# A change to a kernel

A Trainium2 kernel in Tile for eight cores. Each change is traced through the code before it is run; then its result is given, and at the end why.

## The inputs

From the reference program:

~~~python
D_MODEL = 2048
BATCH = 1
SEQ = 512
DEPTH = 1
A_HEADS = 6
A_DK = 128
A_DV = 128
A_CHUNK = 64
B_HEADS = 6
B_DH = 128
B_LATENT = 256
IDX_HEADS = 16
IDX_DIM = 64
TOPK_MAX = 256
Q_BLOCK = 128
C_GROUPS = 4
C_DIM = 128
C_CHUNK = 128
REL_BUCKETS = 32
REL_MAX_DIST = 128
D_FF = 5632
CONV_W = 3
EPS = 1e-6
A_WK = A_HEADS * A_DK
A_WV = A_HEADS * A_DV
B_W = B_HEADS * B_DH
C_W = C_GROUPS * C_DIM
D_MIX = A_WV + B_W + C_W
IN_SIZES = (A_WK, A_WK, A_WV, A_WV, B_W, B_LATENT, IDX_HEADS * IDX_DIM, IDX_DIM, IDX_HEADS, 2 * C_W)
D_IN = A_WK * 2 + A_WV * 2 + B_W + B_LATENT + IDX_HEADS * IDX_DIM + IDX_DIM + IDX_HEADS + 2 * C_W
kernel_name = "hymba_style_hgrn2_dsa_gmlp_trunk"
_first_inputs = setup_float32
_narrow_inputs = setup_float32
~~~

The reference program's inputs, by name, type and shape, before any split over the cores:

~~~text
x: bfloat16 [1, 512, 2048]
norm_mix: bfloat16 [1, 2048]
w_in: bfloat16 [1, 2048, 6224]
lower_bounds: bfloat16 [1, 768]
a_out_gain: bfloat16 [1, 128]
kv_gain: bfloat16 [1, 256]
w_uk: bfloat16 [1, 6, 256, 128]
w_uv: bfloat16 [1, 6, 256, 128]
rel_bias: bfloat16 [32, 6]
gmlp_w: bfloat16 [1, 4, 128, 128]
gmlp_b: bfloat16 [1, 4, 128]
w_out: bfloat16 [1, 2048, 2048]
norm_ffn: bfloat16 [1, 2048]
w_up: bfloat16 [1, 2048, 11264]
conv_w: bfloat16 [1, 3, 11264]
conv_b: bfloat16 [1, 11264]
w_down: bfloat16 [1, 5632, 2048]
norm_final: bfloat16 [2048]
~~~

## The kernel

This version passes the check below. Parts that the changes do not touch are left out, as marked.

~~~python
import math
import ml_dtypes
import numpy as np
import concourse.bass as bass
from concourse import mybir
from concourse.kernels.custom_comms.mesh import (
    tile_mesh_allgather_device,
    tile_mesh_alltoall_device,
)
A = mybir.AluOpType
F = mybir.ActivationFunctionType
BF = mybir.dt.bfloat16
F32 = mybir.dt.float32
FR = mybir.dt.float32r
U16 = mybir.dt.uint16
RG = [list(range(8))]
ALL = ("core_a", "core_b", "hbm")
EPS = 1e-6
NEG = -1e30
def input_shard_spec():
    return {
        "w_out": (None, None, ALL),
        "w_down": (None, ALL, None),
        "norm_ffn": (None, ALL),
        "norm_final": (ALL,),
        "gmlp_w": (None, ("core_a", "core_b"), None, None),
        "gmlp_b": (None, ("core_a", "core_b"), None),
    }
# ... lines 29 to 43 left out
def kernel(tc, ins, outs):
    nc = tc.nc
    V, S, G, PE, SP = nc.vector, nc.scalar, nc.gpsimd, nc.tensor, nc.sync
# ... lines 47 to 68 left out
    NC = consts.shape[1]
# ... lines 70 to 77 left out
    scr = nc.dram_tensor("toep", [7 * 1024], BF)
    NOSYNC = mybir.DependencyInfo(mybir.DependencyClass.NoSync, mybir.DependencyReason.DATA)
    SYNC = mybir.DependencyInfo(mybir.DependencyClass.Sync, mybir.DependencyReason.DATA)
    with tc.sbuf_pool(name="per", bufs=1) as per, tc.psum_pool(name="ps", bufs=1) as psp:
        def mk(pool):
            def f(shape, dt, name, bufs=None, tag=None):
                kw = {}
                if bufs:
                    kw["bufs"] = bufs
                if tag:
                    kw["tag"] = tag
                return pool.tile(shape, dt, name=name, **kw)
            return f
        P = mk(per)
        queue = []
        def ld(out_, in_, depth=3, after=None, order=True):
            i = SP.dma_start(out=out_, in_=in_)
            if order and queue:
                tc.add_manual_dep(i.ins, queue[-1].ins.name, NOSYNC, reason="order")
            if depth and len(queue) >= depth:
                tc.add_manual_dep(i.ins, queue[-depth].ins.name, SYNC, reason="pace")
            if after is not None:
                tc.add_manual_dep(i.ins, after.ins.name, SYNC, reason="pace")
            queue.append(i)
        def mm(name="mm"):
            return psp.tile([128, 512], F32, name=name, tag="mm", bufs=6)
        def trb(shape=(128, 2, 512), dt=BF):
            return psp.tile(list(shape), dt, name="trb", tag="tr", bufs=2)
        def ag(out_, in_, pat, stream):
            tile_mesh_allgather_device(tc, out_, in_, pat, replica_groups=RG, stream=stream)
        cst = P([128, NC], BF, "cst_sb")
        S.dma_start(out=cst[:, 0:128], in_=c_dram[:, 0:128])
# ... lines 110 to 117 left out
        V.memset(half[:], -0.5)
        epsc = P([128, 1], F32, "epsc")
        V.memset(epsc[:], EPS)
        wout = P([128, 16, 256], BF, "wout")
        wupA = P([128, 2, 8, 512], BF, "wupA")
# ... lines 123 to 126 left out
        gfp = P([128, 2], F32, "gfp")
        gfin = P([128, 256], F32, "gfin")
        cw = P([128, 12, 4], F32, "cw")
        with tc.sbuf_pool(name="p1", bufs=1) as p1:
            Q = mk(p1)
            def W4(shape, name, dt=BF):
                return Q(shape, dt, name, tag="w4", bufs=8)
            def T2(name, dt=F32):
                return Q([128, 512], dt, name, tag="t2", bufs=6)
            def T1(name):
                return Q([128, 512], BF, name, tag="t1", bufs=4)
            wz = T1("wz")
            V.memset(wz[:], 0.0)
            wj = T1("wj")
            S.activation(wj[:], wz[:], F.Square)
            wm = mm("wm")
            for i in range(9):
# ... lines 144 to 153 left out
            def ldx(c):
                ld(xs[c][:], xr[:, :, c * 512:(c + 1) * 512], 0)
# ... lines 156 to 164 left out
            def ldA(j, after=None):
                off = pid * 128 + c6 * pid * 256 + c6 * 768 + (768 * j - c6 * (640 * j))
                off = off.with_bounds(min_val=0, max_val=3840)
                wA[j] = W4([128, 16, 128], f"wA{j}")
                for q in range(2):
                    ld(wA[j][:, 8 * q:8 * q + 8], win[:, 8 * q:8 * q + 8, bass.ds(off, 128)], after=after if q == 0 else None)
# ... lines 171 to 184 left out
            iqr = Q([128, 8, 64], FR, "iqr")
            order = tc.manual_schedule(engines={mybir.EngineType.PE})
            order.__enter__()
            xg = {}
            tps = {}
            def tpose(c, kk):
                tps[c, kk] = trb()
                for k2 in range(2):
                    for t in range(4):
                        PE.transpose(tps[c, kk][:, k2, t * 128:t * 128 + 128],
                                     xs[c][:, t, (kk * 2 + k2) * 128:(kk * 2 + k2 + 1) * 128], idb)
            def tevac(c, kk):
                tp = tps[c, kk]
                if kk == 0:
                    xg[c] = Q([128, 4, 512], FR, f"xg{c}", tag="w8", bufs=2)
                for k2 in range(2):
                    kl = kk * 2 + k2
                    k = c * 4 + kl
                    if kk == 0:
                        S.activation(xg[c][:, kl, :], tp[:, k2, :], F.Copy, scale=gk[:, k:k + 1])
                    else:
                        V.tensor_scalar(xg[c][:, kl, :], tp[:, k2, :], gk[:, k:k + 1], None, op0=A.mult)
            def tposes(c, kk):
                tpose(c, kk)
                tevac(c, kk)
            def iqmm(c, kk):
                for kl in (kk * 2, kk * 2 + 1):
                    k = c * 4 + kl
                    PE.matmul(iq_ps[:], lhsT=widr[:, k, 0:128], rhs=xg[c][:, kl, :], start=k == 0, stop=k == 15)
# ... lines 214 to 223 left out
            def xcopies(c):
                V.tensor_copy(xm[:, c * 4:c * 4 + 4, :], xg[c][:, :, bass.ds(pid * 64, 64)])
                if c < 3:
                    i = G.tensor_copy(xT[c][:, 0:2, :], xg[c][:, 0:2, :])
                    tc.add_manual_dep(i.ins, wcast.ins.name, NOSYNC, reason="order")
                    S.copy(xT[c][:, 2, :], xg[c][:, 2, :])
                    V.tensor_copy(xT[c][:, 3, :], xg[c][:, 3, :])
            def ikmm(c):
                for k in range(c * 4, c * 4 + 4):
                    PE.matmul(ik_ps[0:64, 0:80], lhsT=xm[:, k, :], rhs=widr[:, k, 128:208], start=k == 0, stop=k == 15)
# ... lines 234 to 246 left out
            for i in range(4):
                S.activation(T1("jk4")[0:64, :], xmy[:, i * 512:i * 512 + 512], F.Square, accum_out=ss4[0:64, i:i + 1])
            rstd = Q([128, 1], F32, "rstd")
            V.tensor_reduce(rstd[0:64, :], ss4[0:64, :], mybir.AxisListType.X, A.add)
            V.tensor_copy(rstd[64:128, :], rstd[0:64, :])
            V.tensor_scalar(rstd[:], rstd[:], 1.0 / 2048, EPS, op0=A.mult, op1=A.add)
            ipow = G.tensor_tensor(rstd[:], rstd[:], half[:, 0:1], A.pow)
            dg = Q([64, 64], F32, "dg")
# ... lines 255 to 280 left out
            ld(wckv[:, 0:8], win[:, 0:8, 3840:4096], 0)
            bias = Q([128, 3, 512], BF, "bias")
            vis = Q([128, 512], BF, "vis")
            for h in range(2):
# ... lines 285 to 298 left out
            ikT = Q([128, 8, 64], FR, "ikT")
            ag(ikT[:], ag1s[:], "R p f -> S p R f", "a")
            rss = Q([128, 64], F32, "rss")
            gate = V.tensor_copy(rss[:], tp2[:])
            rsb = Q([128, 512], F32, "rsb")
            ag(rsb[:].rearrange("p (a b) -> p a b", a=8), rss[:], "R p f -> S p R f", "c")
            V.tensor_copy(xT[3][:, 0:2, :], xg[3][:, 0:2, :])
            S.copy(xT[3][:, 2:4, :], xg[3][:, 2:4, :])
# ... lines 307 to 313 left out
            tc.add_manual_dep(i.ins, ipow.ins.name, NOSYNC, reason="order")
            def proj_mm(j, t=None, k0=0, k1=16):
                t = t or mm("pj")
                for k in range(k0, k1):
                    PE.matmul(t[:], lhsT=wA[j][:, k, :], rhs=xT[k // 4][:, k % 4, :], start=k == 0, stop=k == 15)
                return t
            def proj_evac(t, dst):
                raw = T2("raw")
                S.copy(raw[:], t[:])
                return G.tensor_tensor(dst, raw[:], rsb[:], A.mult)
            def proj(j, dst):
                proj_evac(proj_mm(j), dst)
# ... lines 326 to 331 left out
            tc.no_sync_barrier()
            order2 = tc.manual_schedule(engines={mybir.EngineType.DVE})
            order2.__enter__()
            V.tensor_copy(bd[0:64, :, 0:64], iqr[0:64])
# ... lines 336 to 338 left out
            def relmm(r):
                rps[r] = mm("rp")
                PE.matmul(rps[r][:], lhsT=bd[:, r, :], rhs=ikT[:], start=True, stop=True)
            for r in range(3):
                relmm(r)
            for r in range(8):
# ... lines 345 to 351 left out
                if r + 3 < 8:
                    relmm(r + 3)
                PE.matmul(sc_ps[:], lhsT=W2[:, r, :], rhs=rl[:], start=r == 0, stop=False)
            PE.matmul(sc_ps[:], lhsT=idb, rhs=vis[:], start=False, stop=True)
            wk = Q([128, 256], F32, "wk")
            V.tensor_copy(wk[0:64, :], sc_ps[0:64, 0:256])
# ... lines 358 to 371 left out
            V.tensor_tensor(oth[:], oth[:], srt[:], A.min)
            V.tensor_reduce(thr[:], oth[:], mybir.AxisListType.X, A.max)
            madd = Q([128, 512], BF, "madd")
            last = V.tensor_scalar(madd[:], sc[:], thr[:], NEG, op0=A.is_lt, op1=A.mult)
# ... lines 376 to 381 left out
            for h in range(2):
                off = (pid * -64 + (448 + 1024 * h)).with_bounds(min_val=1024 * h, max_val=1024 * h + 448)
                ld(bias[h * 64:h * 64 + 64, :, :], bass.AP(scr, off, [[1, 64], [2048, 3], [1, 512]]), 0)
            def sld(out, in_):
                tc.add_manual_dep(SP.dma_start(out=out, in_=in_).ins, queue[-1].ins.name, NOSYNC, reason="order")
# ... lines 387 to 397 left out
            ldA(3)
            mskc = Q([128, 6, 32], U16, "mskc")
            sld(out=mskc[:], in_=m_dram[:, :].rearrange("p (a b) -> p a b", a=6))
            gw = Q([128, 128], BF, "gw")
# ... lines 402 to 405 left out
            sld(out=gb[:], in_=ins["gmlp_b"][0])
            G.dma_start(out=gfin[:], in_=ins["norm_final"][:].partition_broadcast(128))
            bqb = Q([128, 16, 208], BF, "bqb", tag="wx")[:].rearrange("p a b -> p (a b)")
            bqs = bqb[:, 0:1536].rearrange("p (j n) -> p j n", j=3)
# ... lines 410 to 419 left out
            S.activation(ab[:], fF, F.Abs)
            S.activation(ab[:], ab[:], F.Exp, scale=-1.0)
            lf = T2("lf")
            G.tensor_scalar(lf[:], fF, -1.0, 0.0, op0=A.mult, op1=A.max)
            S.activation(ab[:], ab[:], F.Ln, bias=1.0)
            lfr = Q([128, 512], FR, "lfr", tag="t2", bufs=6)
            G.tensor_tensor(lfr[:], lf[:], ab[:], A.add)
            q_ps = proj_mm(0)
            ckf = Q([64, 256], F32, "ckf")
            S.activation(ckf[:], ck_ps[0:64, 0:256], F.Copy, scale=rstd[0:64, :])
            css = Q([64, 1], F32, "css")
            S.activation(T1("cj")[0:64, 0:256], ckf[:], F.Square, accum_out=css[:])
            G.tensor_tensor(ckf[:], ckf[:], kvg[0:64, :], A.mult)
            G.tensor_scalar(css[:], css[:], 1.0 / 256, EPS, op0=A.mult, op1=A.add)
            G.tensor_tensor(css[:], css[:], half[0:64, 0:1], A.pow)
            cks = Q([128, 384], BF, "cks")
            S.activation(cks[0:64, 0:256], ckf[:], F.Copy, scale=css[:])
            S.activation(cks[64:128, 0:256], ckf[:], F.Copy, scale=css[:])
            S.copy(bqs[:, 1, :], fF)
            kt = T2("kt")
            S.activation(kt[:], fF, F.Tanh, scale=-0.5)
            kk_ = Q([128, 512], BF, "kk_")
            G.tensor_scalar(kk_[:], kt[:], 0.5, 0.5, op0=A.mult, op1=A.add)
            proj_evac(q_ps, bqs[:, 0, :])
            i_ps = proj_mm(2, None, 0, 12)
# ... lines 445 to 448 left out
            ckr = Q([128, 8, 384], BF, "ckr")
            ag(ckr[:], cks[:], "R p f -> S p R f", "a")
            ctok = Q([128, 4, 256], BF, "ctok")
            cT = ckr[:, :, 256:384]
# ... lines 453 to 460 left out
            th = T2("th")
            S.activation(th[:], fQ, F.Tanh, scale=0.5)
            proj_mm(2, i_ps, 12, 16)
            iev = proj_evac(i_ps, bqs[:, 2, :])
# ... lines 465 to 467 left out
            tc.add_manual_dep(i.ins, iev.ins.name, NOSYNC, reason="order")
            G.tensor_tensor(sq[:], th[:], fQ, A.add)
            ld(wuv, wuv_d, after=iev)
            ld(xcol[:], xr[:, :, bass.ds(pid * 256, 256)])
# ... lines 472 to 481 left out
            for gu in range(2):
                src = ins["conv_w"][0, :, bass.ds(pid * 704 + 5632 * gu, 704)]
                sld(out=cwr[gu * 4:gu * 4 + 3, :], in_=src)
                sld(out=cwr[gu * 4 + 3:gu * 4 + 4, :], in_=ins["conv_b"][:, bass.ds(pid * 704 + 5632 * gu, 704)])
            def expo(terms):
                ps = mm("ex")
                jobs = [(c, cc_, m) for c in range(4) for cc_, m in terms(c)]
                for n, (c, src_c, m) in enumerate(jobs):
                    PE.matmul(ps[:, c * 128:c * 128 + 128], lhsT=lfT[:, src_c, :], rhs=m,
                              start=n == 0, stop=n == len(jobs) - 1, skip_group_check=True)
                e = T1("lve")
                S.activation(e[:], ps[:], F.Exp, scale=-1.0)
                return e
            def prod(e, h, g1, g2):
                T = Q([128, 512], BF, "lvT", bufs=3)
                v = lambda t: t[:].rearrange("p (b two h) -> p b two h", two=2, h=h)
                ev, Tv = v(e), v(T)
                i1 = g1.tensor_tensor(Tv[:, :, 0, :], ev[:, :, 0, :], v(kk_)[:, :, 0, :], A.mult)
                i2 = g2.tensor_tensor(Tv[:, :, 1, :], ev[:, :, 1, :], v(sq)[:, :, 1, :], A.mult)
                if g2 is V:
                    tc.add_manual_dep(i1.ins, last.ins.name, NOSYNC, reason="order")
                    tc.add_manual_dep(i2.ins, last.ins.name, NOSYNC, reason="order")
                return T
# ... lines 505 to 509 left out
            D = [None]
            def s256(T):
                ps = mm("lv")
                for s in range(2):
                    PE.matmul(ps[:, s * 256:s * 256 + 256], lhsT=T[:, s * 128:s * 128 + 128], rhs=T[:, 256:512], start=True, stop=True)
                S.copy(at3[:].rearrange("p a b -> p (a b)"), ps[:])
            def s128(T):
                ps = mm("lv")
                for s in range(2):
                    PE.matmul(ps[:, s * 128:s * 128 + 128], lhsT=T[:, s * 256:s * 256 + 128], rhs=T[:, s * 256 + 128:s * 256 + 256], start=True, stop=True)
                S.copy(at2[:].rearrange("p a b -> p (a b)"), ps[:, 0:256])
            def sblk(h):
                def f(T):
                    if h == 64:
                        D[0] = mm("D")
                        PE.matmul(D[0][:], lhsT=zerb, rhs=T[:], start=True, stop=False, skip_group_check=True)
                    for c in range(4):
                        for b in range(0, 128, 2 * h):
                            o = c * 128 + b
                            PE.matmul(D[0][b:b + h, o + h:o + 2 * h], lhsT=T[:, o:o + h], rhs=T[:, o + h:o + 2 * h],
                                      start=False, stop=True, skip_group_check=True)
                    if h == 32:
                        S.copy(at[:].rearrange("p a b -> p (a b)"), D[0][:])
                return f
            def ssub(n, a_, b_):
                ps = mm("lv")
                for c in range(4):
                    for j in range(4):
                        o = c * 128 + j * 32
                        PE.matmul(ps[32 * j:32 * j + 32, c * 32:c * 32 + 32], lhsT=a_[:, o:o + 32], rhs=b_[:, o:o + 32],
                                  start=True, stop=True, skip_group_check=True)
                V.copy_predicated(atc[:], mskc[:, n, :].unsqueeze(1).to_broadcast([128, 4, 32]),
                                  ps[:, 0:128].rearrange("p (a b) -> p a b", a=4))
# ... lines 543 to 551 left out
            def ex(i):
                es[i] = expo(steps[i][0])
            def pr(k, g1=None, g2=None):
                Ts[k] = prod(es[k], steps[k][1], g1 or V, g2 or V)
            def st(k):
                steps[k][2](Ts[k])
# ... lines 558 to 560 left out
            def cunit(j):
                t = mm("cj")
                for k in range(16):
                    PE.matmul(t[:, 0:256], lhsT=wc[j][:, k, :], rhs=xT[k // 4][:, k % 4, bass.ds(hsel * 256, 256)], start=k == 0, stop=k == 15)
                w_ = T2(f"cu{j}")
                f, f2 = w_[:, 0:256], w_[:, 256:512]
                i = V.tensor_tensor(f, t[:, 0:256], rsb[:, bass.ds(hsel * 256, 256)], A.mult)
                tc.add_manual_dep(i.ins, last.ins.name, NOSYNC, reason="order")
                gef[j] = (f, f2)
            def cact(j):
                f, f2 = gef[j]
                i = S.activation(f2, f, F.Square, scale=math.sqrt(0.044715))
                tc.add_manual_dep(i.ins, iql.ins.name, NOSYNC, reason="order")
                i = V.scalar_tensor_tensor(f2, f2, 1.0, f, op0=A.add, op1=A.mult)
                tc.add_manual_dep(i.ins, nmi[1 - j].ins.name, NOSYNC, reason="order")
                S.activation(f2, f2, F.Tanh, scale=math.sqrt(2.0 / math.pi))
                V.scalar_tensor_tensor(f2, f2, 1.0, f, op0=A.add, op1=A.mult)
                ge[j] = f2
            pes = {}
            nmi = []
            def logits(p):
                t = mm("lg")
                for c in range(2):
                    PE.matmul(t[:], lhsT=ql[:, c, 2 * p:2 * p + 2, :].rearrange("p a b -> p (a b)"),
                              rhs=cT[:, :, c * 64:c * 64 + 64], start=c == 0, stop=False)
                PE.matmul(t[:], lhsT=flip, rhs=bias[:, p, :], start=False, stop=True)
                nm = Q([128, 1], F32, "nm", bufs=2)
                nmi.append(V.tensor_reduce(nm[:], t[:], mybir.AxisListType.X, A.max, negate=True))
                pe = Q([128, 512], BF, "pe", bufs=3)
                sm = Q([128, 1], F32, "sm", bufs=2)
                S.activation(pe[:], t[:], F.Exp, bias=nm[:], accum_out=sm[:])
                V.reciprocal(sm[:], sm[:])
                V.tensor_scalar(pe[:], pe[:], sm[:], None, op0=A.mult)
                pes[p] = pe
            def ptr(p):
                tp = trb((128, 4, 128), BF)
                for st_ in range(4):
                    PE.transpose(tp[:, st_, :], pes[p][:, st_ * 128:st_ * 128 + 128], idb)
                (V.tensor_copy if p % 2 else S.copy)(pT[:, :, p * 128:p * 128 + 128], tp[:])
# ... lines 600 to 602 left out
            def gpart(n):
                g_ps[0] = proj_mm(3, g_ps[0], 4 * n, 4 * n + 4)
                if n == 3:
                    V.tensor_tensor(fG, g_ps[0][:], rsb[:], A.mult)
                    S.activation(th2[:], fG, F.Tanh, scale=0.5)
            th2 = T2("th2")
            ex(0)
# ... lines 610 to 612 left out
            for p in range(3):
                (G if p else V).tensor_tensor(bias[:, p, :], bias[:, p, :], madd[:], A.add)
            for h in range(0, 6, 3):
                tp = trb((128, 3, 2, 128), BF)
# ... lines 617 to 634 left out
            for c in range(2):
                t = mm("ql")
                for h in range(6):
                    PE.matmul(t[:, h * 64:h * 64 + 64], lhsT=ukT[:, h, c, :], rhs=bqr[:, h % 3, 6 + h // 3, :], start=True, stop=True)
                iql = S.activation(ql[:, c].rearrange("p a b -> p (a b)"), t[:, 0:384], F.Copy, scale=128.0 ** -0.5)
            ex(3)
            st(0)
# ... lines 642 to 664 left out
            rv = Q([128, 2], F32, "rv")
            V.tensor_scalar(rv[:], mv[:, :, 1], 4 * EPS, None, op0=A.add)
            G.tensor_tensor(rv[:], rv[:], half[:, 0:2], A.pow)
            cunit(0)
            for n in range(2):
                V.tensor_scalar(vn[:, n, :], tp[:, n, :], mv[:, n, 0:1], rv[:, n:n + 1], op0=A.subtract, op1=A.mult)
            pr(5)
            ex(6)
# ... lines 673 to 686 left out
            for n in range(2):
                PE.matmul(mx[:, n * 128:n * 128 + 128], lhsT=vn[:, n, :], rhs=gwT[:], start=n == 0, stop=False, skip_group_check=True)
                PE.matmul(mx[:, n * 128:n * 128 + 128], lhsT=onesb[0:1, :], rhs=gb[:], start=False, stop=n == 1, skip_group_check=True)
            oC = Q([128, 256], BF, "oC")
            V.scalar_tensor_tensor(oC[:], mx[:, 0:256], 0.5, ge[0], op0=A.mult, op1=A.mult)
            ag(mixC[:], oC[:], "R p f -> S p R f", "d")
            st(6)
            st(7)
# ... lines 695 to 706 left out
            for j in range(2):
                for tt in range(4):
                    PE.matmul(xps[j][:, tt * 128:tt * 128 + 128], lhsT=xcol[:, tt, j * 128:j * 128 + 128], rhs=idb, start=tt == 0, stop=False, skip_group_check=True)
            o_ps = mm("o_ps")
            first = True
            for t in range(4):
                PE.matmul(o_ps[:, t * 128:t * 128 + 128], lhsT=itok[:, t, :], rhs=at[:, t, :], start=first, stop=False, skip_group_check=True)
                first = False
            for s in range(2):
                PE.matmul(o_ps[:, s * 256 + 128:s * 256 + 256], lhsT=itok[:, 2 * s, :], rhs=at2[:, s, :], start=False, stop=False, skip_group_check=True)
            for s in range(2):
                PE.matmul(o_ps[:, 256:512], lhsT=itok[:, s, :], rhs=at3[:, s, :], start=False, stop=s == 1, skip_group_check=True)
            i = V.scalar_tensor_tensor(sg[:], th2[:], 1.0, fG, op0=A.add, op1=A.mult)
            tc.add_manual_dep(i.ins, iat.ins.name, NOSYNC, reason="order")
            t = mm("ob")
            for h in range(6):
                for c in range(2):
                    PE.matmul(t[:, h * 64:h * 64 + 64], lhsT=wuv[:, h, c, :], rhs=ol[:, c, h * 64:h * 64 + 64], start=c == 0, stop=c == 1)
            oB = Q([128, 384], BF, "oB")
            V.tensor_copy(oB[:], t[:, 0:384])
            ag(mixB[:], oB[:].rearrange("p (a b) -> p a b", a=6), "R p a f -> S p R a f", "a")
            osq = T1("osq")
            on = mm("on")
            r4 = Q([128, 4], F32, "r4")
            r4r = Q([128, 4], FR, "r4r")
            aogf = Q([128, 1], F32, "aogf")
            G.tensor_scalar(aogf[:], aog[:], 0.25 * 128 ** 0.5, None, op0=A.mult)
            og = T2("og")
            orr = mm("orr")
            oA = [T1(f"oA{h}")[:, 0:256] for h in range(2)]
            for h in range(2):
                S.activation(osq[:, h * 256:h * 256 + 256], o_ps[:, h * 256:h * 256 + 256], F.Square, scale=0.5)
            for h in range(2):
                for c in (2 * h, 2 * h + 1):
                    PE.matmul(on[:, c:c + 1], lhsT=osq[:, c * 128:c * 128 + 128], rhs=onesb[:, 0:1], start=c == 0, stop=c == 3, skip_group_check=True)
                c2 = slice(2 * h, 2 * h + 2)
                ir4 = V.tensor_scalar(r4[:, c2], on[:, c2], 128 * EPS, None, op0=A.add)
                G.tensor_tensor(r4r[:, c2], r4[:, c2], half[:, c2], A.pow)
            def xB(h, j):
                for k in range(6):
                    PE.matmul(xps[j][:, h * 256:h * 256 + 256], lhsT=wout[:, 6 + k, j * 128:j * 128 + 128], rhs=mixB[:, 4 * h:4 * h + 4, k, :],
                              start=False, stop=False, skip_group_check=True)
            def xC(h, j):
                for g in range(4):
                    PE.matmul(xps[j][:, h * 256:h * 256 + 256], lhsT=wout[:, 12 + g, j * 128:j * 128 + 128], rhs=mixC[:, 2 * g + h, :],
                              start=False, stop=False, skip_group_check=True)
            xC(0, 0)
            xC(0, 1)
            for h in range(2):
                hs = slice(h * 256, h * 256 + 256)
                iog = V.scalar_tensor_tensor(og[:, hs], o_ps[:, hs], aogf[:], sg[:, hs], op0=A.mult, op1=A.mult)
                tc.add_manual_dep(iog.ins, ir4.ins.name, NOSYNC, reason="order")
                for c in (2 * h, 2 * h + 1):
                    PE.matmul(orr[:, c * 128:c * 128 + 128], lhsT=r4r[:, c:c + 1].to_broadcast([128, 128]), rhs=idr, start=c == 0, stop=c == 3, skip_group_check=True)
                V.tensor_tensor(oA[h], og[:, hs], orr[:, hs], A.mult)
                ag(mixA[h][:], oA[h], "R p f -> S p R f", "cd"[h])
            xC(1, 0)
            xC(1, 1)
            tp = trb((128, 2), BF)
            PE.transpose(tp[:], gfr[:], idb[0:2, 0:2])
            V.tensor_copy(gfp[:], tp[:])
            tpc = trb((128, 6, 8), BF)
            for i in range(6):
                n = 128 if i < 5 else 64
                PE.transpose(tpc[0:n, i, :], cwr[:, i * 128:i * 128 + n], idb[0:8, 0:8])
            for i in range(5):
                V.tensor_copy(cw[:, 2 * i:2 * i + 2, :], tpc[:, i, :].rearrange("p (a b) -> p a b", a=2))
            V.tensor_copy(cw[0:64, 10, :], tpc[0:64, 5, 0:4])
            V.tensor_copy(cw[64:128, 10, :], tpc[0:64, 5, 4:8])
        with tc.sbuf_pool(name="p2", bufs=1, reuse_waits="tile") as p2:
            R = mk(p2)
            h2 = [R([128, 2, 8, 256], BF, f"h2_{j}") for j in range(2)]
            x2 = R([128, 2, 512], F32, "x2")
            x2h = R([128, 2, 512], BF, "x2h")
            x2l = R([128, 2, 512], BF, "x2l")
            h2s = [[R([128, 256], BF, f"h2s{j}{h}") for h in range(2)] for j in range(2)]
            sq2 = R([128, 2, 512], BF, "sq2")
            for h in range(2):
                hs = slice(h * 256, h * 256 + 256)
                for j in range(2):
                    xB(h, j)
                for j in range(2):
                    for k in range(6):
                        PE.matmul(xps[j][:, hs], lhsT=wout[:, k, j * 128:j * 128 + 128], rhs=mixA[h][:, k, :], start=False, stop=k == 5 and h == 1, skip_group_check=True)
                    V.tensor_scalar(h2s[j][h][:], xps[j][:, hs], gfp[:, j:j + 1], None, op0=A.mult)
                    ag(h2[j][:, h], h2s[j][h][:], "R p f -> S p R f", "abcd"[2 * h + j])
            for j in range(2):
                S.activation(sq2[:, j], xps[j][:], F.Square)
                S.copy(x2[:, j], xps[j][:])
            act = [R([128, 512], BF, f"act{i}") for i in range(6)]
            aT = [R([128, 514], BF, f"aT{i}") for i in range(4)]
            for a in aT:
                G.memset(a[:, 0:2], 0.0)
            na = [0]
            wupB = R([128, 2, 8, 896], BF, "wupB")
            wdn = R([128, 6, 2048], BF, "wdn")
            def load_rest(m):
                for dst, n, off in ((0, 448, 256), (512, 384, 5888), (448, 64, 6272)):
                    for j in range(2):
                        ld(wupB[:, j, :, dst:dst + n], wupr[j, :, :, bass.ds(pid * 704 + off, n)], after=m)
                for k in range(6):
                    n = 128 if k < 5 else 64
                    ld(wdn[0:n, k, :], ins["w_down"][0, k * 128:k * 128 + n, :])
                ld(wdn[64:128, 5, :], ins["w_down"][0, 640:704, :])
            def up_pass(lhs, ci):
                t = pre.pop(ci, None)
                if t is None:
                    t = mm("up")
                    for j in range(2):
                        for r in range(8):
                            PE.matmul(t[:], lhsT=lhs(j, r), rhs=h2[j][:, :, r, :], start=j == 0 and r == 0, stop=j == 1 and r == 7)
                a = aT[na[0] % 4]
                na[0] += 1
                V.tensor_tensor(a[:, 2:514], t[:], rs2[:], A.mult)
                y = R([128, 512], F32, "y", bufs=4)
                S.activation(y[:], a[:, 2:514], F.Identity, scale=cw[:, ci, 2:3], bias=cw[:, ci, 3:4])
                V.scalar_tensor_tensor(y[:], a[:, 1:513], cw[:, ci, 1:2], y[:], op0=A.mult, op1=A.add)
                V.scalar_tensor_tensor(y[:], a[:, 0:512], cw[:, ci, 0:1], y[:], op0=A.mult, op1=A.add)
                return y
            def wcol(i, gu):
                if i < 2:
                    o = gu * 256 + i * 128
                    return lambda j, r: wupA[:, j, r, o:o + 128]
                o = gu * 512 + (i - 2) * 128
                return lambda j, r: wupB[:, j, r, o:o + 128]
            np_ = 4
            cols = [(0, 0), (0, 1), (1, 0), (1, 1)]
            pre = {i: mm("up") for i in range(np_)}
            def piece(j, h):
                for i in range(np_):
                    lhs = wcol(*cols[i])
                    for r in range(8):
                        m = PE.matmul(pre[i][:, h * 256:h * 256 + 256], lhsT=lhs(j, r), rhs=h2[j][:, h, r, :],
                                      start=j == 0 and h == 0 and r == 0, stop=j == 1 and h == 1 and r == 7, skip_group_check=True)
                    if i == 0 and j == 0 and h == 0:
                        load_rest(m)
            piece(0, 0)
            st_ps = mm("st")
            for j in range(2):
                PE.matmul(st_ps[0:16, :], lhsT=selb, rhs=sq2[:, j], start=j == 0, stop=j == 1)
            sts = R([16, 512], BF, "sts")
            V.tensor_copy(sts[:], st_ps[0:16, :])
            str_ = R([128, 512], BF, "str_")
            ag(str_[:], sts[:], "R p f -> S (R p) f", "a")
            piece(1, 0)
            piece(0, 1)
            t = mm("st2")
            PE.matmul(t[:], lhsT=onesb, rhs=str_[:], start=True, stop=True)
            rs2 = R([128, 512], F32, "rs2")
            S.activation(rs2[:], t[:], F.Ln, scale=1.0 / 2048, bias=epsc[:])
            S.activation(rs2[:], rs2[:], F.Exp, scale=-0.5)
            piece(1, 1)
            order.__exit__(None, None, None)
            V.tensor_copy(x2h[:], x2[:])
            V.tensor_tensor(x2l[:], x2[:], x2h[:], A.subtract)
            for i in range(5):
                yg = up_pass(wcol(i, 0), 2 * i)
                sl = R([128, 512], F32, "sl", bufs=2)
                S.activation(sl[:], yg[:], F.Silu)
                yu = up_pass(wcol(i, 1), 2 * i + 1)
                V.tensor_tensor(act[i][:], sl[:], yu[:], A.mult)
            ym = up_pass(lambda j, r: wupB[:, j, r, 384:512], 10)
            sl = R([128, 512], F32, "sl", bufs=2)
            S.activation(sl[0:64, :], ym[0:64, :], F.Silu)
            yu = R([64, 512], F32, "yu")
            V.tensor_copy(yu[:], ym[64:128, :])
            V.tensor_tensor(act[5][0:64, :], sl[0:64, :], yu[:], A.mult)
            V.tensor_copy(act[5][64:128, :], act[5][0:64, :])
            rcvs = {}
            snds, rcvs2, frs, dns = {}, {}, {}, {}
            wd4 = wdn[:].rearrange("p k (s h f) -> p k s h f", h=2, f=128)
            def rhs(t, n, k):
                if t == 3:
                    return wd4[:, k, 4 * (n % 2):4 * (n % 2) + 4, n // 2, :]
                return wdn[:, k, n * 512:n * 512 + 512]
            def down5(t, n):
                dns[t, n] = mm("dn")
                for k in range(5):
                    PE.matmul(dns[t, n][:], lhsT=act[k][:, t * 128:t * 128 + 128], rhs=rhs(t, n, k), start=k == 0, stop=False)
            def down(t, m):
                ts = slice(t * 128, t * 128 + 128)
                for i in range(2):
                    if (t, 2 * m + i) not in dns:
                        down5(t, 2 * m + i)
                for i in range(2):
                    ps = slice(64 * i, 64 * i + 64)
                    PE.matmul(dns[t, 2 * m + i][:], lhsT=act[5][ps, ts], rhs=rhs(t, 2 * m + i, 5)[ps], start=False, stop=True)
                if t == 3:
                    snds[m] = R([128, 8, 128], BF, f"sndh{m}", tag="snd", bufs=2)
                    dst = [snds[m][:, 4 * i:4 * i + 4, :] for i in range(2)]
                else:
                    if m == 0:
                        snds[t] = R([128, 8, 256], BF, "snd", bufs=2)
                    dst = [snds[t][:, 4 * m + 2 * i:4 * m + 2 * i + 2, :] for i in range(2)]
                for i in range(2):
                    (S.copy if i or (t, m) == (2, 1) else V.tensor_copy)(dst[i].rearrange("p a b -> p (a b)"), dns[t, 2 * m + i][:])
                if t < 3 and m == 1:
                    rcvs[t] = R([128, 8, 256], BF, "rcv", bufs=4)
                    tile_mesh_alltoall_device(tc, rcvs[t][:], snds[t][:], "R p S f -> S p R f", replica_groups=RG, stream="ab"[t % 2])
                if t == 3:
                    if m == 0:
                        rcvs[3] = R([128, 2, 8, 128], BF, "rcv3", tag="rcv", bufs=4)
                    tile_mesh_alltoall_device(tc, rcvs[3][:, m], snds[m][:], "R p S f -> S p R f", replica_groups=RG, stream="ba"[m])
            def residual(y, t, j, last):
                ts = slice(t * 128, t * 128 + 128)
                js = slice(j * 128, j * 128 + 128)
                PE.matmul(y[:, js], lhsT=x2h[:, j, ts], rhs=idb, start=j == 0, stop=False, skip_group_check=True)
                PE.matmul(y[:, js], lhsT=x2l[:, j, ts], rhs=idb, start=False, stop=last, skip_group_check=True)
            def total(t):
                rcv = rcvs[t]
                y = mm("yf")
                for j in range(2):
                    residual(y, t, j, j == 1 and t < 2)
                fs = R([128, 258], BF, "fs", bufs=2)
                sst = R([128, 1], F32, "sst", bufs=2)
                if t == 2:
                    for r in range(8):
                        PE.matmul(y[:, 0:256], lhsT=idb, rhs=rcv[:, r, :], start=False, stop=r == 7, skip_group_check=True)
                    ys = y[:, 0:256]
                else:
                    ys = R([128, 512], F32, "ysum", tag="y", bufs=4)[:, 0:256]
                    V.tensor_reduce(ys, rcv[:].rearrange("p r f -> p f r"), mybir.AxisListType.X, A.add)
                    V.tensor_tensor(ys, ys, y[:, 0:256], A.add)
                jk = R([128, 256], F32, "jk")
                S.activation(jk[:], ys, F.Square, accum_out=sst[:])
                V.tensor_tensor(fs[:, 0:256], ys, gfin[:], A.mult)
                V.tensor_copy(fs[:, 256:257], sst[:])
                V.tensor_tensor(fs[:, 257:258], sst[:], fs[:, 256:257], A.subtract)
                frs[t] = R([128, 8, 258], BF, "fr", bufs=4)
                ag(frs[t][:], fs[:], "R p f -> S p R f", "cd"[t % 2])
            sst3 = [R([128, 1], F32, f"sst3{h}") for h in range(2)]
            fr3 = R([128, 2064], BF, "fr3", tag="fr", bufs=4)
            fr3 = [fr3[:, 0:1024].rearrange("p (r f) -> p r f", r=8), fr3[:, 1024:2064].rearrange("p (r f) -> p r f", r=8)]
            def half_total(h):
                y = mm("yh")
                ts = slice(384, 512)
                PE.matmul(y[:, 0:128], lhsT=x2h[:, h, ts], rhs=idb, start=True, stop=False, skip_group_check=True)
                PE.matmul(y[:, 0:128], lhsT=x2l[:, h, ts], rhs=idb, start=False, stop=False, skip_group_check=True)
                for r in range(8):
                    PE.matmul(y[:, 0:128], lhsT=idb, rhs=rcvs[3][:, h, r, :], start=False, stop=r == 7, skip_group_check=True)
                fs = R([128, 258], BF, "fsh", tag="y", bufs=4)
                jk = R([128, 256], F32, "jk")
                S.activation(jk[:, 0:128], y[:, 0:128], F.Square, accum_out=sst3[h][:])
                ifs = V.tensor_tensor(fs[:, 0:128], y[:, 0:128], gfin[:, h * 128:h * 128 + 128], A.mult)
                if h == 1:
                    V.tensor_tensor(sst3[1][:], sst3[1][:], sst3[0][:], A.add)
                    V.tensor_copy(fs[:, 128:129], sst3[1][:])
                    ifs = V.tensor_tensor(fs[:, 129:130], sst3[1][:], fs[:, 128:129], A.subtract)
                ag(fr3[h], fs[:, 0:128 + 2 * h], "R p f -> S p R f", "dc"[h])
                return ifs
            def scale(src):
                tot = R([128, 1], F32, "tot", bufs=2)
                V.tensor_reduce(tot[:], src, mybir.AxisListType.XY, A.add)
                S.activation(tot[:], tot[:], F.Sqrt, scale=1.0 / 2048, bias=epsc[:])
                V.reciprocal(tot[:], tot[:])
                return tot
            def final(t, store=True):
                ts = slice(t * 128, t * 128 + 128)
                ob = R([128, 8, 256], BF, "ob", **(dict(tag="rcv", bufs=4) if t == 3 else dict(bufs=2)))
                if t < 3:
                    tot = scale(frs[t][:, :, 256:258])
                    V.tensor_scalar(ob[:], frs[t][:, :, 0:256], tot[:], None, op0=A.mult)
                    if store:
                        SP.dma_start(out=out[0, ts, :], in_=ob[:].rearrange("p a b -> p (a b)"))
                    return ob
                else:
                    tot = scale(fr3[1][:, :, 128:130])
                    for g in range(2):
                        gs = slice(4 * g, 4 * g + 4)
                        for h in range(2):
                            if g == 0:
                                V.tensor_scalar(ob[:, gs, h * 128:h * 128 + 128], fr3[h][:, gs, 0:128], tot[:], None, op0=A.mult)
                            else:
                                S.activation(ob[:, gs, h * 128:h * 128 + 128], fr3[h][:, gs, 0:128], F.Copy, scale=tot[:])
                        SP.dma_start(out=out[0, ts, g * 1024:g * 1024 + 1024], in_=ob[:, gs].rearrange("p a b -> p (a b)"))
            with tc.manual_schedule(engines={mybir.EngineType.PE, mybir.EngineType.DVE, mybir.EngineType.Activation}):
                for n in range(4):
                    down5(0, n)
                down(0, 0)
                down(0, 1)
                down(1, 0)
                total(0)
                sqd = R([128, 1], F32, "sqd")
                S.activation(sqd[:], epsc[:], F.Sqrt)
                down(1, 1)
                down(2, 0)
                down(2, 1)
                final(0)
                total(1)
                down(3, 0)
                down(3, 1)
                ob1 = final(1, False)
                total(2)
                half_total(0)
                ifs = half_total(1)
                i = SP.dma_start(out=out[0, 128:256, :], in_=ob1[:].rearrange("p a b -> p (a b)"))
                tc.add_manual_dep(i.ins, ifs.ins.name, SYNC, reason="order")
                final(2)
                final(3)
~~~

## The check

Each version is built for the chip and then run in the instruction-level simulator with its race detector on. The run must end, and the outputs must be finite and agree with the reference within bounds. A version can fail by a data race, a semaphore race, a deadlock, NaN or inf, wrong values, a read of memory that it has not written, or a refusal by the build. The simulator fills memory that was never written with NaN and refuses most reads of bytes that still belong to an earlier tile. Tile gives a tile its slot at its first write; tiles of one tag take their slots in the order in which the code first writes them, while other ready work may be reordered; a deadlock over slots is found when the kernel is built.

## Change 1, to the kernel above

~~~diff
--- before.py
+++ after.py
@@ -917,8 +917,7 @@
                 y = mm("yf")
                 for j in range(2):
                     residual(y, t, j, j == 1 and t < 2)
-                fs = R([128, 258], BF, "fs", bufs=2)
-                sst = R([128, 1], F32, "sst", bufs=2)
+                fs = R([128, 258], U16, "fs", bufs=2)
                 if t == 2:
                     for r in range(8):
                         PE.matmul(y[:, 0:256], lhsT=idb, rhs=rcv[:, r, :], start=False, stop=r == 7, skip_group_check=True)
@@ -928,15 +927,14 @@
                     V.tensor_reduce(ys, rcv[:].rearrange("p r f -> p f r"), mybir.AxisListType.X, A.add)
                     V.tensor_tensor(ys, ys, y[:, 0:256], A.add)
                 jk = R([128, 256], F32, "jk")
-                S.activation(jk[:], ys, F.Square, accum_out=sst[:])
-                V.tensor_tensor(fs[:, 0:256], ys, gfin[:], A.mult)
-                V.tensor_copy(fs[:, 256:257], sst[:])
-                V.tensor_tensor(fs[:, 257:258], sst[:], fs[:, 256:257], A.subtract)
-                frs[t] = R([128, 8, 258], BF, "fr", bufs=4)
+                S.activation(jk[:], ys, F.Square, accum_out=fs[:, 256:258].bitcast(F32))
+                V.tensor_tensor(fs[:, 0:256].bitcast(BF), ys, gfin[:], A.mult)
+                frs[t] = R([128, 8, 258], U16, "fr", bufs=4)
                 ag(frs[t][:], fs[:], "R p f -> S p R f", "cd"[t % 2])
-            sst3 = [R([128, 1], F32, f"sst3{h}") for h in range(2)]
-            fr3 = R([128, 2064], BF, "fr3", tag="fr", bufs=4)
-            fr3 = [fr3[:, 0:1024].rearrange("p (r f) -> p r f", r=8), fr3[:, 1024:2064].rearrange("p (r f) -> p r f", r=8)]
+            fr3 = R([128, 2080], U16, "fr3", tag="fr", bufs=4)
+            fr3 = [fr3[:, h * 1040:h * 1040 + 1040].rearrange("p (r f) -> p r f", r=8) for h in range(2)]
+            sq2d = R([128, 2], F32, "sq2d")
+            sqd, tota = sq2d[:, 0:1], sq2d[:, 1:2]
             def half_total(h):
                 y = mm("yh")
                 ts = slice(384, 512)
@@ -944,40 +942,38 @@
                 PE.matmul(y[:, 0:128], lhsT=x2l[:, h, ts], rhs=idb, start=False, stop=False, skip_group_check=True)
                 for r in range(8):
                     PE.matmul(y[:, 0:128], lhsT=idb, rhs=rcvs[3][:, h, r, :], start=False, stop=r == 7, skip_group_check=True)
-                fs = R([128, 258], BF, "fsh", tag="y", bufs=4)
+                fs = R([128, 258], U16, "fsh", tag="y", bufs=4)
                 jk = R([128, 256], F32, "jk")
-                S.activation(jk[:, 0:128], y[:, 0:128], F.Square, accum_out=sst3[h][:])
-                ifs = V.tensor_tensor(fs[:, 0:128], y[:, 0:128], gfin[:, h * 128:h * 128 + 128], A.mult)
-                if h == 1:
-                    V.tensor_tensor(sst3[1][:], sst3[1][:], sst3[0][:], A.add)
-                    V.tensor_copy(fs[:, 128:129], sst3[1][:])
-                    ifs = V.tensor_tensor(fs[:, 129:130], sst3[1][:], fs[:, 128:129], A.subtract)
-                ag(fr3[h], fs[:, 0:128 + 2 * h], "R p f -> S p R f", "dc"[h])
+                ifs = S.activation(jk[:, 0:128], y[:, 0:128], F.Square, accum_out=fs[:, 128:130].bitcast(F32))
+                V.tensor_tensor(fs[:, 0:128].bitcast(BF), y[:, 0:128], gfin[:, h * 128:h * 128 + 128], A.mult)
+                ag(fr3[h], fs[:, 0:130], "R p f -> S p R f", "db"[h])
                 return ifs
-            def scale(src):
+            def scale(src, bias):
                 tot = R([128, 1], F32, "tot", bufs=2)
-                V.tensor_reduce(tot[:], src, mybir.AxisListType.XY, A.add)
-                S.activation(tot[:], tot[:], F.Sqrt, scale=1.0 / 2048, bias=epsc[:])
+                V.tensor_reduce(tot[:], src.bitcast(F32), mybir.AxisListType.XY, A.add)
+                S.activation(tot[:], tot[:], F.Sqrt, scale=1.0 / 2048, bias=bias)
                 V.reciprocal(tot[:], tot[:])
                 return tot
             def final(t, store=True):
                 ts = slice(t * 128, t * 128 + 128)
                 ob = R([128, 8, 256], BF, "ob", **(dict(tag="rcv", bufs=4) if t == 3 else dict(bufs=2)))
                 if t < 3:
-                    tot = scale(frs[t][:, :, 256:258])
-                    V.tensor_scalar(ob[:], frs[t][:, :, 0:256], tot[:], None, op0=A.mult)
+                    tot = scale(frs[t][:, :, 256:258], epsc[:])
+                    V.tensor_scalar(ob[:], frs[t][:, :, 0:256].bitcast(BF), tot[:], None, op0=A.mult)
                     if store:
                         SP.dma_start(out=out[0, ts, :], in_=ob[:].rearrange("p a b -> p (a b)"))
                     return ob
                 else:
-                    tot = scale(fr3[1][:, :, 128:130])
+                    V.tensor_reduce(tota, fr3[0][:, :, 128:130].bitcast(F32), mybir.AxisListType.XY, A.add)
+                    V.tensor_scalar(tota, tota, 1.0 / 2048, EPS, op0=A.mult, op1=A.add)
+                    tot = scale(fr3[1][:, :, 128:130], tota)
                     for g in range(2):
                         gs = slice(4 * g, 4 * g + 4)
                         for h in range(2):
                             if g == 0:
-                                V.tensor_scalar(ob[:, gs, h * 128:h * 128 + 128], fr3[h][:, gs, 0:128], tot[:], None, op0=A.mult)
+                                V.tensor_scalar(ob[:, gs, h * 128:h * 128 + 128], fr3[h][:, gs, 0:128].bitcast(BF), tot[:], None, op0=A.mult)
                             else:
-                                S.activation(ob[:, gs, h * 128:h * 128 + 128], fr3[h][:, gs, 0:128], F.Copy, scale=tot[:])
+                                S.activation(ob[:, gs, h * 128:h * 128 + 128], fr3[h][:, gs, 0:128].bitcast(BF), F.Copy, scale=tot[:])
                         SP.dma_start(out=out[0, ts, g * 1024:g * 1024 + 1024], in_=ob[:, gs].rearrange("p a b -> p (a b)"))
             with tc.manual_schedule(engines={mybir.EngineType.PE, mybir.EngineType.DVE, mybir.EngineType.Activation}):
                 for n in range(4):
@@ -986,18 +982,17 @@
                 down(0, 1)
                 down(1, 0)
                 total(0)
-                sqd = R([128, 1], F32, "sqd")
-                S.activation(sqd[:], epsc[:], F.Sqrt)
+                S.activation(sqd, epsc[:], F.Sqrt)
                 down(1, 1)
                 down(2, 0)
+                final(0)
                 down(2, 1)
-                final(0)
                 total(1)
                 down(3, 0)
                 down(3, 1)
-                ob1 = final(1, False)
                 total(2)
                 half_total(0)
+                ob1 = final(1, False)
                 ifs = half_total(1)
                 i = SP.dma_start(out=out[0, 128:256, :], in_=ob1[:].rearrange("p a b -> p (a b)"))
                 tc.add_manual_dep(i.ins, ifs.ins.name, SYNC, reason="order")
~~~

### Trace

1. The hunks in order, without judgement.
   - `total`: `fs` becomes U16 [128, 258] and the `sst` tiles go. `accum_out` now writes `fs[:, 256:258].bitcast(F32)`, the product writes `fs[:, 0:256].bitcast(BF)`, and `frs[t]` becomes U16.
   - `fr3` becomes U16 [128, 2080], two views of 8 x 130. The `sst3` tiles go. `sq2d` [128, 2] F32 arrives, split into `sqd` and `tota`.
   - `half_total`: `fsh` becomes U16, each half gathers 130 columns, `ifs` becomes the Square, and the streams become `"db"[h]`.
   - `scale` takes a bias and reduces fp32 views. `final(3)` builds `tota` first.
   - Order: `final(0)` moves ahead of `down(2, 1)`, and `final(1, False)` moves between the two half totals.

2. `fs` in `total`. Are the bitcast views aligned, and are all bytes written? Columns 256 and 257 are bytes 512 to 515, one fp32 at a multiple of 4. Columns 0 to 255 are bytes 0 to 511. ScalarE writes the first range and VectorE the second. They do not overlap and together cover the 516 bytes that `ag(frs[t][:], fs[:], ...)` sends. The accumulator output is [128, 1] fp32 in SBUF, as the old `sst[:]` was. No integer conversion occurs: the writes carry F32 and BF, and only the transfer sees U16, on both sides.

3. The `frs` read. `frs[t][:, :, 256:258].bitcast(F32)` has a row step of 258 U16 = 516 bytes = 129 fp32. Row r starts at 516r + 512: 512 for r=0, 2576 for r=4, 4124 for r=7. All divide by 4. The result is [128, 8, 1]; reducing XY gives [128, 1] fp32 in `tot`, so no low-precision sum arises. Formerly hi and lo bf16 parts were summed over 16 columns; now 8 whole fp32 values are. The meaning is the same and the precision better.

4. `fr3`. The comprehension `[fr3[:, h * 1040:h * 1040 + 1040]... for h in range(2)]` runs to the end before the name is rebound, so both views come from the tile. Each is 8 x 130. Half 1 starts at byte 2080; its row r statistic is at 2080 + 260r + 256, which is 2336 at r=0 and 4156 at r=7, ending at 4160, exactly the row's end. The step of 130 U16 is 65 fp32. `ag(fr3[h], fs[:, 0:130], ...)` sends 130 columns into 130. Of `fsh`, columns 0 to 127 come from VectorE and 128 to 129 from ScalarE; the unwritten columns 130 to 257 are not sent.

5. Space. The `fr` tag goes from 4128 to 4160 bytes per slot, which is 129 to 130 units of 32, so +128 over four slots. `sq2d` adds 32. Two `sst`, two `sst3` and `sqd` give back 5 x 32 = 160. At a padding of 32 bytes the net is zero.

6. Arithmetic of the last block. Formerly the sum of squares over both halves went out with half 1. Now `tota` = sum of half 0 over ranks, times 1/2048, plus EPS. The call `scale(fr3[1][:, :, 128:130], tota)` computes Sqrt(sum1/2048 + tota), which is the full mean square plus EPS, as the ACTIVATE form func(scale*in+bias) gives in the Trainium skill's ScalarE page. For `t < 3` the bias is `epsc[:]`, value EPS. `tota` is written by `tensor_reduce`, rescaled by `tensor_scalar`, then read by ScalarE. These are tracked accesses of one tile, so Tile puts the waits in. The VectorE page warns that a same-engine read after write is not safe by itself; these are tracked pairs too.

7. `sq2d` as a shared tile. ScalarE writes bytes 0 to 3 in the warm-up `S.activation(sqd, epsc[:], F.Sqrt)`; VectorE later writes bytes 4 to 7. Is anything read unwritten? `sqd` is never read, and `tota` is read only after `tensor_reduce` has written it. The bufs=1 tag has one tile, so no slot wait arises.

8. `final(0)` before `down(2, 1)`. Can the fixed order close a cycle? VectorE waits for the gather of `frs[0]`, and ScalarE's Sqrt waits for that reduce. The gather needs `total(0)` on every core, which needs the exchange of `snds[0]`, sent at `down(0, 1)`. All are earlier in every engine's order. The copies of `down(2, 1)` are both on ScalarE by `(t, m) == (2, 1)`; they start later but nothing ahead needs them. `rcvs[2]` is used only in `total(2)`. No cycle.

9. `final(1, False)` after `half_total(0)`. It needs `frs[1]`, gathered in `total(1)`. `half_total(0)` needs `rcvs[3][:, 0]` from `down(3, 0)`. Both precede. `total(2)` needs a third `fs` of two slots: the first is released when the gather of `fs` 0 ends, already awaited by `final(0)`. Tag `ob`: ob0, ob1, then ob2 in `final(2)` takes ob0's slot after its store, which waits only on `final(0)`. `tot` with two slots runs 0, 1, 2, 3, each read before its successor two later.

10. The other rotating tags. `rcv`: four receives, then `ob` of block 3 in the slot of `rcvs[0]`, last read in `total(0)`. `fr`: frs 0, 1, 2 and fr3 fill four slots with no reuse. `y`: the tiles `ysum` twice and `fsh` twice follow the `up_pass` tiles, whose readers are all earlier in order. For `fsh` the first writer in the code is now ScalarE instead of VectorE; the slot is taken at the first write. `jk` is one slot written only by ScalarE.

11. The ob1 store. `tc.add_manual_dep(i.ins, ifs.ins.name, SYNC, reason="order")` now names the Square of `half_total(1)`. That instruction exists before the dependency is made, and `ob1` is written before it. SP waiting on ScalarE blocks nothing that the Square needs: `rcvs[3]` comes from sends already issued.

12. Stream `b` for the last gather. Among the earlier users of `b` are the gather of `h2[1]` half 0, the exchange of block 1, and the exchange of `rcvs[3][:, 0]`. The new gather follows `half_total(1)`, after `half_total(0)` has consumed that last exchange, so the stream's previous work has arrived at this core. Could a peer still be behind? The gather's handshake lies in `tile_mesh_allgather_device`, which is not printed. The code mixes the two kinds on one stream: `"a"` carries the gather of `str_` and then exchanges. Here it is the reverse succession, so some doubt stays. Program order is the same on all cores, so the succession matches everywhere. On `d` the gathers of `total(1)` and half 0 remain as before.

13. Weighing. Nothing printed produces a fault: views are aligned, every sent byte is written, the statistic is the same sum, slots return in order. The riskiest new access is the ScalarE accumulator write into the U16 tile that VectorE fills beside it; `accum_out=fs[:, 256:258].bitcast(F32)` against `fs[:, 0:256].bitcast(BF)` are disjoint, aligned byte ranges, and this closes it. What remains open is the stream change and acceptance of the width-changing bitcast by the builder. The forecast is a pass.

Verdict before the run: it passes the check (chance of passing: 83 in 100).

### Result

The version passed the check.

## Why change 1 passed

A near version produced NaN or inf:

~~~text
concourse.bass_interp.WorkerFailure: Worker process crashed during simulation: 3 (exit code 1), 4 (exit code 1), 5 (exit code 1), 8 (exit code 1)
Worker 3 raised bass_rust.NonfiniteError: fs_1787 has 1 nan elements, 0.0030281007751937986%
(The other workers' errors are in this exception's `raised`, and on stderr.)
~~~

From that version to this one (the hunks that bear on the fault; 2 others are left out):

~~~diff
--- before.py
+++ after.py
@@ -918,5 +918,5 @@
                 for j in range(2):
                     residual(y, t, j, j == 1 and t < 2)
-                fs = R([128, 258], BF, "fs", bufs=2)
+                fs = R([128, 258], U16, "fs", bufs=2)
                 if t == 2:
                     for r in range(8):
@@ -929,8 +929,8 @@
                 jk = R([128, 256], F32, "jk")
                 S.activation(jk[:], ys, F.Square, accum_out=fs[:, 256:258].bitcast(F32))
-                V.tensor_tensor(fs[:, 0:256], ys, gfin[:], A.mult)
-                frs[t] = R([128, 8, 258], BF, "fr", bufs=4)
+                V.tensor_tensor(fs[:, 0:256].bitcast(BF), ys, gfin[:], A.mult)
+                frs[t] = R([128, 8, 258], U16, "fr", bufs=4)
                 ag(frs[t][:], fs[:], "R p f -> S p R f", "cd"[t % 2])
-            fr3 = R([128, 2080], BF, "fr3", tag="fr", bufs=4)
+            fr3 = R([128, 2080], U16, "fr3", tag="fr", bufs=4)
             fr3 = [fr3[:, h * 1040:h * 1040 + 1040].rearrange("p (r f) -> p r f", r=8) for h in range(2)]
             sq2d = R([128, 2], F32, "sq2d")
@@ -943,8 +943,8 @@
                 for r in range(8):
                     PE.matmul(y[:, 0:128], lhsT=idb, rhs=rcvs[3][:, h, r, :], start=False, stop=r == 7, skip_group_check=True)
-                fs = R([128, 258], BF, "fsh", tag="y", bufs=4)
+                fs = R([128, 258], U16, "fsh", tag="y", bufs=4)
                 jk = R([128, 256], F32, "jk")
                 ifs = S.activation(jk[:, 0:128], y[:, 0:128], F.Square, accum_out=fs[:, 128:130].bitcast(F32))
-                V.tensor_tensor(fs[:, 0:128], y[:, 0:128], gfin[:, h * 128:h * 128 + 128], A.mult)
+                V.tensor_tensor(fs[:, 0:128].bitcast(BF), y[:, 0:128], gfin[:, h * 128:h * 128 + 128], A.mult)
                 ag(fr3[h], fs[:, 0:130], "R p f -> S p R f", "db"[h])
                 return ifs
~~~

The place most likely to break is the fp32 statistic stored in two 16-bit columns of the gathered tile. In the passing version `fs = R([128, 258], U16, "fs", bufs=2)` makes the container an integer one, so any half of an fp32 is an ordinary value. Floats appear only through views, such as `accum_out=fs[:, 256:258].bitcast(F32)`, `fs[:, 0:256].bitcast(BF)`, and `src.bitcast(F32)` in `scale`.

The near version wrote the same fp32 bits but declared `fs` as BF. Its message, `fs_1787 has 1 nan elements, 0.0030281007751937986%`, is one element of 128 x 258 = 33024. The message names no column. By elimination the element is the low half of a sum of squares: a NaN in a product column, or in the high half, would have been read as NaN through the BF or F32 view in the passing version too and refused there, and that version passed. The low 16 bits are arbitrary mantissa, and a pattern with all eight bf16 exponent bits set and a nonzero fraction reads as NaN. About 1 low half in 256 has that exponent, so one hit among 128 is ordinary.

The deciding rule is that the simulator, where it checks an operand that an instruction or a DMA reads for NaN, does so in the dtype of the view it is read through; the gather reads `fs[:]` with no bitcast, so here that is the declared dtype. The rule is settled from the simulator's source, and the message and the differing lines agree with it. The bytes sent are the same in both versions, so the failure belongs to the checker. A chip was not run.

The trace in hindsight. The forecast was right. Step 2 decided it: "the writes carry F32 and BF, and only the transfer sees U16" names the protection, but the trace never asked why U16 is needed, that half an fp32 read as bf16 may be NaN. Step 9 says more than the code shows in "already awaited by `final(0)`": `final(0)` waits for `frs[0]` to arrive at this core, which does not by itself show that this core's own sends out of `fs` have ended; the slot wait that Tile sets covers that. Step 12 rested on the unprinted `tile_mesh_allgather_device`, and step 13 left open "acceptance of the width-changing bitcast by the builder"; the result settles both for this check.

To carry over. When fp32 bits are packed into a narrower tile for a transfer, check the dtype of the view through which it is read, which is the tile's declared dtype where the read takes no bitcast: through a bf16 view half an fp32 can count as NaN in the simulator, through a U16 view it cannot.
